# A change to a kernel

A Trainium2 kernel in Tile. Each change is traced through the code before it is run; then its result is given, and at the end why.

## The inputs

From the reference program:

~~~python
D_MODEL = 1024
BATCH = 1
SEQ = 1024
DEPTH = 1
GRID_W = 64
CTX_LEN = 256
N_HEADS = 8
HEAD_DIM = 64
ATTN_W = N_HEADS * HEAD_DIM
WIN_ROWS_MAX = 8
WIN_COLS = 16
FOURIER_GROUPS = 4
FOURIER_GROUP_DIM = 64
FOURIER_W = FOURIER_GROUPS * FOURIER_GROUP_DIM
CONV_W = 256
CONV_K = 31
N_BRANCHES = 3
NORM_EPS = 1e-6
IN_SIZES = (ATTN_W,) * 4 + (FOURIER_W,) * 2 + (CONV_W,) * 3 + (D_MODEL,) * N_BRANCHES
IN_W = sum(IN_SIZES)
kernel_name = 'hybrid_natten_fourier_conformer_prefix_block'
_drawn_inputs = setup_inputs
def setup_inputs(seed: int = 0) -> dict:
    key = jax.random.key(seed)
    ks = jax.random.split(key, 20)
    def nrm(k, shape, s):
        return jax.random.normal(k, shape, jnp.float32) * s
    return {
        'x': nrm(ks[0], (BATCH, SEQ, D_MODEL), 1.0),
        'c': nrm(ks[1], (BATCH, D_MODEL), 1.0),
        'ctx': nrm(ks[2], (BATCH, CTX_LEN, D_MODEL), 1.0),
        'c_ctx': nrm(ks[3], (D_MODEL,), 1.0),
        'w_mod': nrm(ks[4], (DEPTH, D_MODEL, 3 * D_MODEL), 0.5 * D_MODEL ** -0.5),
        'b_mod': nrm(ks[5], (DEPTH, 3 * D_MODEL), 0.01),
        'g_pre': 1.0 + nrm(ks[6], (DEPTH, D_MODEL), 0.02),
        'g_post': 1.0 + nrm(ks[7], (DEPTH, D_MODEL), 0.02),
        'w_in': nrm(ks[8], (DEPTH, D_MODEL, IN_W), D_MODEL ** -0.5),
        'rpb': nrm(ks[9], (DEPTH, N_HEADS, 2 * WIN_ROWS_MAX - 1, 2 * WIN_COLS - 1), 0.5),
        'w_four': nrm(ks[10], (DEPTH, FOURIER_W, FOURIER_W), FOURIER_W ** -0.5),
        'conv_dw': nrm(ks[11], (DEPTH, CONV_K, CONV_W), CONV_K ** -0.5),
        'conv_db': nrm(ks[12], (DEPTH, CONV_W), 0.01),
        'conv_ln_g': 1.0 + nrm(ks[13], (DEPTH, CONV_W), 0.02),
        'conv_ln_b': nrm(ks[14], (DEPTH, CONV_W), 0.01),
        'w_pw': nrm(ks[15], (DEPTH, CONV_W, CONV_W), CONV_W ** -0.5),
        'p_attn': nrm(ks[16], (DEPTH, ATTN_W, D_MODEL), ATTN_W ** -0.5),
        'p_four': nrm(ks[17], (DEPTH, FOURIER_W, D_MODEL), FOURIER_W ** -0.5),
        'p_conv': nrm(ks[18], (DEPTH, CONV_W, D_MODEL), CONV_W ** -0.5),
        'w_out': nrm(ks[19], (DEPTH, D_MODEL, D_MODEL), D_MODEL ** -0.5),
    }
def setup_inputs(seed=0):
    import zlib
    import numpy as np
    out = dict(_drawn_inputs(seed))
    spreads = {}
    factors = {'b_mod': 5.172,
     'g_pre': 6.523,
     'g_post': 25.982,
     'rpb': 5.323,
     'conv_db': 50.985,
     'conv_ln_g': 39.654,
     'conv_ln_b': 64.0}
    for name, (base, spread) in spreads.items():
        noise = np.random.default_rng([zlib.crc32(name.encode()), seed]).standard_normal(out[name].shape)
        drawn = base * np.exp(spread * noise) if base else spread * noise
        out[name] = jnp.asarray(drawn.astype(out[name].dtype))
    for name, factor in factors.items():
        out[name] = (out[name] * factor).astype(out[name].dtype)
    return out
~~~

## The kernel

This version passes the check below. Parts that the changes do not touch are left out, as marked.

~~~python
import math
from contextlib import ExitStack
import numpy as np
import concourse.bass as bass
import concourse.tile as tile
from concourse import mybir
from concourse._compat import with_exitstack
from concourse.masks import make_identity
F32 = mybir.dt.float32
F32R = mybir.dt.float32r
BF16 = mybir.dt.bfloat16
AF = mybir.ActivationFunctionType
ALU = mybir.AluOpType
PSUM = bass.MemoryType.PSUM
DRAM = bass.MemoryType.DRAM
P = 128
D = 1024
T = 1024
TC = 256
KT = D // P
EPS = 1e-6
OFF = 1.0e30
BIG = 3.0e38
GW = 64
ROWS = T // GW
CONV_K = 31
PADL = CONV_K // 2
RPB_R0 = 5
RPB_ROWS = 26
RPB_PITCH = 32
# ... lines 31 to 33 left out
COL_BSH, COL_BSC, COL_GPRE, COL_C, COL_DB, COL_LG, COL_LB, COL_DW = 0, 8, 16, 24, 40, 42, 44, 46
NCOL = COL_DW + 2 * CONV_K
def dap(ap, offset, dims):
    return bass.AP(tensor=ap.tensor, offset=ap.offset + offset, ap=dims)
def f32(ap):
    return ap.bitcast(F32)
@with_exitstack
def block_kernel(ctx: ExitStack, tc: tile.TileContext, x, ctxt, wmodp, wgate,
# ... lines 42 to 44 left out
    def after(later, earlier):
        tc.add_manual_dep(later.ins, earlier.ins.name,
                          mybir.DependencyInfo(mybir.DependencyClass.NoSync, mybir.DependencyReason.DATA),
                          reason="issue order")
    def pools(stack, **kw):
        return stack.enter_context(tc.tile_pool(reuse_waits="tile", **kw))
    dpool = ctx.enter_context(tc.tile_pool(name="dpool", bufs=1, space=DRAM))
    vd = dpool.tile([T + TC, D], F32, name="vd")
    fcd = dpool.tile([8, P, T], F32, name="fcd")
    thd = dpool.tile([16, P, T], F32, name="thd")
    wsd = dpool.tile([8, P, 1024], F32, name="wsd")
    cst = ctx.enter_context(tc.tile_pool(name="cst", bufs=1))
    wp = ctx.enter_context(tc.tile_pool(name="wp", bufs=2))
    hstack = ctx.enter_context(ExitStack())
    hp = pools(hstack, name="hp", bufs=1)
    colt = cst.tile([P, NCOL], F32, name="colt")
    sp.dma_start(colt, cols)
    ident = cst.tile([P, P], F32, name="ident")
    make_identity(nc, ident)
    mhalf = cst.tile([P, 1], F32, name="mhalf")
    pool.memset(mhalf, -0.5)
    ones = cst.tile([P, P], F32, name="ones")
    pool.memset(ones, 1.0)
    hb = cst.tile([P, 4], F32, name="hb")
    dve.tensor_scalar(out=hb, in0=colt[:, COL_LG:COL_LG + 4], scalar1=0.5, scalar2=None, op0=ALU.mult)
    hh = [hp.tile([P, T], F32R, tag=f"hh{k}", name=f"hh{k}") for k in range(KT)]
    hl = [hp.tile([P, T], F32R, tag=f"hl{k}", name=f"hl{k}") for k in range(KT)]
    def split(src, hi, lo, lo_eng=None):
        return act.copy(hi, src), (lo_eng or pool).tensor_tensor(out=lo, in0=src, in1=f32(hi), op=ALU.subtract)
    wq = []
    held = []
    state = {"raw": 0, "spl": 0, "grain": 2}
    def wreq(ap, k, n, parts=1, lo=None):
        wq.append([ap, k, n, None, None, None, parts, lo])
        return len(wq) - 1
    def emit_raw(i):
        while state["raw"] <= min(i, len(wq) - 1):
            e = wq[state["raw"]]
            t = wp.tile([P, e[1], e[2]], F32, tag="raw", bufs=2, name=f"raw{state['raw']}")
            sp.dma_start(t, e[0])
            e[3] = t
            state["raw"] += 1
    def emit_split(i):
        while state["spl"] <= min(i, len(wq) - 1):
# ... lines 89 to 94 left out
            e[4] = wp.tile([P, e[1], e[2]], F32R, tag="whi", name=f"whi{j}")
            e[5] = wp.tile([P, e[1], e[2]], F32R, tag="wlo", name=f"wlo{j}")
# ... lines 97 to 103 left out
    def wget(i):
        emit_split(i)
        emit_raw(i + 1)
        emit_split(i + 1)
        emit_raw(i + 2)
        return wq[i][4], wq[i][5]
    def wcol(c0, parts=1):
        return wreq(w_in[:, c0:c0 + P].rearrange("(k p) c -> p k c", p=P), KT, P, parts)
    def mm3(ps, wh, wl, mh, ml, start, stop, **kw):
        pe.matmul(ps, wh, mh, start=start, stop=False, **kw)
        pe.matmul(ps, wh, ml, start=False, stop=False, **kw)
        pe.matmul(ps, wl, mh, start=False, stop=stop, **kw)
    def tokens_half(pm, wh, wl, half):
        ps = pm.tile([P, 512], F32, tag="m", name="ps")
        s = slice(half * 512, half * 512 + 512)
        for k in range(KT):
            mm3(ps, wh[:, k], wl[:, k], hh[k][:, s], hl[k][:, s], k == 0, k == KT - 1)
            if (k + 1) % state["grain"] == 0 and k < KT - 1:
                yield None
        yield ps
    def run(gen):
        ps = None
        for v in gen:
            if v is not None:
                ps = v
        return ps
    def wv(ch, kk):
        return wreq(w_in[kk * 512:(kk + 1) * 512, V0 + ch * 256:V0 + ch * 256 + 256]
                    .rearrange("(k p) c -> p k c", p=P), 4, 256, 2, [pool, pool if (ch, kk) == (1, 1) else dve])
    def wdft(m, ch):
        return wreq(m[:, ch * 256:(ch + 1) * 256].rearrange("(k p) c -> p k c", p=P), 4, 256, 2, None)
# ... lines 135 to 152 left out
    i_p = [0] * 8
    plan = [["s0", "q1"], ["k2", "q2"], ["k3", "q3"], ["g2", "g3"]]
    for what in sum(plan, []) + ["s1"]:
        n = int(what[1])
# ... lines 157 to 181 left out
    H = (slice(0, 512), slice(512, 1024))
    def wide(tag, name):
        return wp.tile([P, KT, P], F32, tag=tag, name=name).rearrange("p k c -> p (k c)")
    sct = p0.tile([P, KT, 32], F32, name="sct")
    pool.memset(sct, 0.0)
    cth2 = p0.tile([P, 2 * KT], F32, name="cth2")
# ... lines 188 to 192 left out
    sel = p0.tile([P, 2], F32, name="sel")
# ... lines 194 to 200 left out
    mods = [cst.tile([P, 2, KT], F32, name=f"mods{v}") for v in range(2)]
    sv, av, svc, avc = mods[0][:, 0], mods[0][:, 1], mods[1][:, 0], mods[1][:, 1]
    def mod_load(a):
        for kk in range(KT // 2):
            t = wts[a, kk] = pz.tile([P, D], F32, tag="wmod", name="wt", bufs=8)
            sp.dma_start(t, wmodp[(a * KT // 2 + kk) * P:(a * KT // 2 + kk + 1) * P, :])
    def mod_rows(a):
        mps[a] = (ps0.tile([P, 512], F32, tag="c2_1", name="mps", bufs=1) if a < 2 else
                  pst0.tile([P, 512], F32, tag="tp", name="mps"))
        for k in range(KT):
            j = 32 * (k % 4)
            pe.matmul(mps[a][j:j + 32], sct[:, k], wts[a, k // 2][:, k % 2 * 512:k % 2 * 512 + 512],
                      start=k < 4, stop=k >= 4)
        r = mrow[a] = p0.tile([P, 512], F32, tag="mrow", name="mrow", bufs=1)
        act.copy(r, mps[a])
    def mod_cols(a):
        r = mrow[a]
        ps = pst0.tile([P, 4, 2], F32, tag="tp", name="mc")
        for q in range(4):
            pe.matmul(ps[:, q], r[:, q * P:(q + 1) * P], sel, start=True, stop=True)
        ks = slice(2 * a, 2 * a + 2)
        for v in range(2):
            dve.tensor_tensor(out=mods[v][:, :, ks], in0=ps.rearrange("p (s q) v -> p s q v", s=2)[:, :, :, v],
                              in1=colt[:, 0:2 * KT].rearrange("p (s k) -> p s k", s=2)[:, :, ks], op=ALU.add)
            dve.tensor_tensor(out=mods[v][:, 1, ks], in0=mods[v][:, 1, ks],
                              in1=colt[:, COL_GPRE + 2 * a:COL_GPRE + 2 * a + 2], op=ALU.mult)
    def norm_load(src, i, pl):
        xt = pl.tile([P, D], F32, tag=f"x{i}", name=f"x{i}")
        sp.dma_start(xt, src[i * P:(i + 1) * P, :])
        return xt
    def norm_scale(xt, pl, jp, jtag, eng=None):
        jk = jp.tile([P, D], F32, tag=jtag, name="sq", bufs=1)
        ms = pl.tile([P, 1], F32, tag="ms", name="ms", bufs=3)
# ... lines 234 to 236 left out
        else:
            ss = pl.tile([P, 1], F32, tag="ss", name="ss", bufs=3)
            act.activation(jk, xt, AF.Square, accum_out=ss)
            dve.tensor_scalar(out=ms, in0=ss, scalar1=1.0 / D, scalar2=EPS, op0=ALU.mult, op1=ALU.add)
        rs = pl.tile([P, 1], F32, tag="rs", name="rs", bufs=3)
# ... lines 242 to 246 left out
    def w0_load(k):
        w0[k] = [pz.tile([P, 384], F32, tag="w0r", name="wr", bufs=4)]
        sp.dma_start(w0[k][0], w_in[k * P:(k + 1) * P, CA0:CA0 + 384])
    def w0_split(k, lo=None):
        w0[k] += [pz.tile([P, 384], F32R, tag=f"w0{x}", name=f"w0{x}", bufs=4) for x in "hl"]
        split(*w0[k], lo)
    xT = {}
    def turn_bank(k, h):
        tag = {2: "c0_1", 3: "c1_1", 4: "c0_0", 5: "c1_0", 6: "c0_1", 7: "c1_1"}.get(k) if h == 0 else None
        return (ps0.tile([P, 512], F32, tag=tag, name="tp", bufs=1) if tag else
                pst0.tile([P, 512], F32, tag="tp", name="tp"))
    def turn_out(k, tp, eng):
        xT[k, 0] = p0.tile([P, 512], F32, name=f"xT{k}")
        if eng is act:
            act.copy(xT[k, 0], tp)
        else:
            dve.tensor_copy(xT[k, 0], tp)
    def turn(k, h, eng=None):
        tp = turn_bank(k, h)
        for i in range(4):
            pe.transpose(tp[:, i * P:(i + 1) * P], xts[h * 4 + i][:, k * P:(k + 1) * P], ident)
        if h == 0:
            turn_out(k, tp, eng)
        else:
            xT[k, h] = tp
            h_part(k, h)
    def h_part(k, h):
        src, t = xT[k, h], pz.tile([P, 512], F32, tag="h32", name="h32", bufs=3)
        act.activation(hh[k][:, H[h]], src, AF.Identity, scale=av[:, k:k + 1], bias=sv[:, k:k + 1])
        dve.tensor_scalar(out=t, in0=src, scalar1=av[:, k:k + 1], scalar2=sv[:, k:k + 1], op0=ALU.mult, op1=ALU.add)
        dve.tensor_tensor(out=hl[k][:, H[h]], in0=t, in1=f32(hh[k][:, H[h]]), op=ALU.subtract)
    def c_part(k, h):
        _, wh, wl = w0[k]
        if k == 0:
            for c in range(3):
                c_ps[c][h] = ps0.tile([P, 512], F32, tag=f"c{c}_{h}", name=f"c{c}_{h}", bufs=1)
# ... lines 283 to 290 left out
    def scales(i, eng=None):
        return norm_scale(xts[i], p0, p0 if eng is None else pz, "sq" if eng is None else "junk", eng)
# ... lines 293 to 388 left out
    UE, UW = 529, 1060
    u = [cv.tile([P, UW], F32, tag=f"u{c}", name=f"u{c}") for c in range(2)]
    cacc = [cva.tile([P, T + 2], F32, name=f"cacc{c}") for c in range(2)]
# ... lines 392 to 395 left out
    def glu(c, h, ca, cb):
        th = gt.tile([P, 512], F32, tag="gth", name="th")
        act.activation(th, cb, AF.Tanh, scale=0.5)
        dst = u[c].rearrange("p (r x) -> p r x", r=2)[:, :, 7 + 256 * h:263 + 256 * h]
        th, ca = (v.rearrange("p (x r) -> p r x", r=2) for v in (th, ca))
        dve.scalar_tensor_tensor(out=dst, in0=th, scalar=1.0, in1=ca, op0=ALU.add, op1=ALU.mult)
    dwt = colt[:, COL_DW:COL_DW + 2 * CONV_K]
    dve.tensor_scalar(out=dwt, in0=dwt, scalar1=0.5, scalar2=None, op0=ALU.mult)
    def wk(c, k):
        return dwt[:, c * CONV_K + k:c * CONV_K + k + 1]
    wsum2 = cv.tile([P, 2, 16], F32, name="wsum2")
# ... lines 407 to 410 left out
    cb_ = cv.tile([P, 512], F32, tag="cb_", name="cb_")
    def fir(acc, src, ws, n, first=None):
        for k, w in enumerate(ws):
            v = src[:, k:k + n]
            if k > 0:
                tc.keep_in_program_order(dve.scalar_tensor_tensor(
                    out=acc, in0=v, scalar=w, in1=acc, op0=ALU.mult, op1=ALU.add))
            elif first is None:
                dve.tensor_scalar(out=acc, in0=v, scalar1=w, scalar2=None, op0=ALU.mult)
            else:
                dve.scalar_tensor_tensor(out=acc, in0=v, scalar=w, in1=first, op0=ALU.mult, op1=ALU.subtract)
            yield
# ... lines 423 to 426 left out
        yield from fir(pa, ue, [wk(c, k) for k in range(0, CONV_K, 2)], 513)
        yield from fir(cb_, uo, [wk(c, k) for k in range(1, CONV_K, 2)], 512)
# ... lines 429 to 437 left out
    ca1 = [cv.tile([P, 512], F32, tag=f"ca1{h}", name=f"ca1{h}") for h in range(2)]
# ... lines 439 to 441 left out
    def conv_all():
        for c in range(2):
            yield from conv_gen(c)
    conv = conv_all()
    def taps(n):
        for _ in range(n):
            next(conv, None)
# ... lines 449 to 452 left out
    kctx = [kcp.tile([P, 2, TC], F32R, name=f"kctx{p}") for p in range(4)]
    bx = ExitStack()
    hcp = pools(bx, name="hcp", bufs=1)
    ch_ = [hcp.tile([P, TC], F32R, name=f"ch{k}") for k in range(KT)]
    cl_ = [hcp.tile([P, TC], F32R, name=f"cl{k}") for k in range(KT)]
    yf = [hcp.tile([P, T], F32, name=f"yf{m}") for m in range(2)]
    fa = pools(bx, name="fa", bufs=1)
    uts = [fa.tile([P, T], F32, tag=f"fold{c}", name=f"ut{c}") for c in range(2)]
# ... lines 461 to 465 left out
    def defer(n, f):
        if now[0] is None:
            f()
        else:
            later.append((now[0] + n, f))
    def put_k(dst, ps, s):
        for h_, (a, b) in enumerate(((0, 64), (64, 0))):
            act.activation(dst[a:a + 64, h_, s], ps[a:a + 64], AF.Copy, scale=-0.125)
            def low(h_=h_, a=a, b=b):
                dve.scalar_tensor_tensor(out=dst[b:b + 64, h_, s], in0=ps[a:a + 64], scalar=-0.125,
                                         in1=f32(dst[a:a + 64, h_, s]), op0=ALU.mult, op1=ALU.subtract)
            defer(1 + h_, low)
    def gate_tile(wi, pmx, tmp, pre, post):
        wh, wl = wget(wi)
        for h in range(2):
# ... lines 481 to 483 left out
            th = tmp.tile([P, 512], F32, tag="gth", name="th")
            act.activation(th, ps, AF.Tanh, scale=0.5)
            s = slice(h * 512, h * 512 + 512)
            def gate(th=th, ps=ps, s=s):
                dve.scalar_tensor_tensor(out=th, in0=th, scalar=1.0, in1=ps, op0=ALU.add, op1=ALU.mult)
                pool.tensor_tensor(out=post(s), in0=pre(s), in1=th, op=ALU.mult)
            defer(1, gate)
            yield
    def col_tile(wi, use):
        wh, wl = wget(wi)
        for h in range(2):
            for v in tokens_half(pm, wh, wl, h):
                if v is not None:
                    use(h, v)
                yield
    vcount = []
    def vtag():
        vcount.append(0)
        i = len(vcount) % 4
        return {"tag": "vs", "bufs": 2} if i < 2 else {"tag": ("e32", "o32")[i - 2], "bufs": 1}
    def value_part(ch, wi, tiles):
        wh, wl = wget(i_v[ch][wi])
        for t in range(10):
# ... lines 507 to 515 left out
            if wi == 1 and t % 2 == 1:
                for i in range(2):
                    vs = hb2["p"].tile([P, 2, 4, 64], F32R, **vtag(), name="vs")
# ... lines 519 to 523 left out
    def context_keys(p):
        wh, wl = wget(i_kc[p])
        ps = pm.tile([P, 256], F32, tag="m", name="ps")
        for k in range(KT):
            mm3(ps, wh[:, k], wl[:, k], ch_[k], cl_[k], k == 0, k == KT - 1)
            if k == 3:
                yield
        put_k(kctx[p], ps, slice(0, TC))
        yield
    def dft_part(ch, i, eo):
        wh, wl = wget(i_dft[ch][i])
        eo.append(pm.tile([P, 2, 256], F32, tag="m", name="eo"))
# ... lines 536 to 542 left out
        for m in range(2):
            pse, pso = eo[0][:, m], eo[1][:, m]
            es = b2.tile([P, 256], F32, tag="es", name="es")
# ... lines 546 to 554 left out
    def put_th(row):
        def use(h, v):
            th = gt.tile([P, 512], F32, tag="gth", name="th")
            act.activation(th, v, AF.Tanh, scale=0.5)
            sp.dma_start(thd[row][:, h * 512:h * 512 + 512], th)
        return use
    hb2 = {}
    def main_b():
# ... lines 563 to 565 left out
        for what in border:
            n = int(what[1])
            if what[0] == "v":
                if what[2] == "0":
                    tiles = [pm.tile([P, 2, 256], F32, tag="m", name="ps") for _ in range(5)]
# ... lines 571 to 583 left out
    def adv(n):
        for _ in range(n):
            next(main, None)
            tap["acc"] += tap["rate"]
            while tap["acc"] >= 1.0:
                tap["acc"] -= 1.0
                taps(1)
# ... lines 591 to 593 left out
    def ln_tile(what, i, dt=F32):
        return ln["p"].tile([P, 512], dt, tag=f"{what}{i % 2}", name=what)
    def pair_sum(i, v0, v1):
        t, hi, lo = ln_tile("oh", i), ln_tile("eh", i, F32R), ln_tile("el", i, F32R)
        dve.tensor_tensor(out=t, in0=v0, in1=v1, op=ALU.add)
        split(t, hi, lo, dve)
        return hi, lo
    def channel_norm():
        omat = ln["p"].tile([P, P], F32R, tag="h_bc", name="omat")
        act.activation(omat, ones, AF.Copy, scale=1.0 / 256.0)
        vs8 = cva.tile([P, 8], F32, name="vs8")
        rs8 = cva.tile([P, 8], F32, name="rs8")
# ... lines 606 to 610 left out
        for h, s in enumerate(halves):
            mean = pm.tile([P, 512], F32, tag="m", name="mean")
# ... lines 613 to 622 left out
        for h in range(2):
            pv_ = pm.tile([P, 4, 2], F32, tag="m", name="pv_")
# ... lines 625 to 637 left out
        for h, s in enumerate(halves):
            rsb.append(pm.tile([P, 512], F32, tag="m", name="rsb"))
            pe.matmul(rsb[h], ones, dgs[h], start=True, stop=True)
            zz.append([])
            for c in range(2):
# ... lines 643 to 650 left out
                zz[h].append([(cv if t[0] == "c" else ln["p"]).tile([P, 512], F32R, tag=t, name="zz") for t in p_])
# ... lines 652 to 654 left out
        yc = [cv.tile([P, UW], F32, tag=f"u{m}", name=f"yc{m}")[:, 0:T] for m in range(2)]
        for h in range(2):
            for m in range(2):
                ms = slice(m * P, (m + 1) * P)
                ps = pm.tile([P, 512], F32, tag="m", name="ps")
# ... lines 660 to 679 left out
    for k in range(KT):
        adv(1)
        tp = pt_.tile([P, 256], F32, tag="t", name="tp")
        for i in range(2):
            pe.transpose(tp[:, i * P:(i + 1) * P], cts[i][:, k * P:(k + 1) * P], ident)
        h32 = cz.tile([P, 256], F32, tag="h32", name="h32")
# ... lines 686 to 693 left out
    def half_load(src, shape, tag, bp, b2, rtag=None):
        r = b2.tile(shape, F32, tag=rtag or f"cr{tag}", name=f"r_{tag}", bufs=2 if rtag else 1)
        sp.dma_start(r, src)
        hi = bp.tile(shape, F32R, tag=f"h_{tag}", name=f"h_{tag}")
        lo = bp.tile(shape, F32R, tag=f"l_{tag}", name=f"l_{tag}")
        split(r, hi, lo)
        return hi, lo
# ... lines 701 to 703 left out
    ef, of, alt = [], [], []
    def fold(c):
        ut = uts[c]
        e32 = b2.tile([P, 512], F32, tag="e32", name="e32", bufs=1)
        o32 = b2.tile([P, 512], F32, tag="o32", name="o32", bufs=1)
# ... lines 709 to 713 left out
        eh, el = bp.tile([P, 512], F32R, tag=f"eh{c}", name=f"eh{c}"), bp.tile([P, 512], F32R, tag=f"el{c}", name=f"el{c}")
        oh, ol = bp.tile([P, 512], F32R, tag=f"oh{c}", name=f"oh{c}"), bp.tile([P, 512], F32R, tag=f"ol{c}", name=f"ol{c}")
# ... lines 716 to 719 left out
    def fold_alt(c):
        ut = uts[c]
        df = b2.tile([P, 512], F32, tag="e32", name="df", bufs=1)
        a32 = b2.tile([P, 2], F32, tag="a32", name="a32")
        pool.tensor_copy(a32[:, 0:1], ut[:, 512:513])
        dve.tensor_tensor(out=df, in0=ut[:, 0:T:2], in1=ut[:, 1:T:2], op=ALU.subtract)
        dve.tensor_reduce(out=a32[:, 1:2], in_=df, axis=mybir.AxisListType.X, op=ALU.add)
        ah, al = bp.tile([P, 2], F32R, name=f"ah{c}"), bp.tile([P, 2], F32R, name=f"al{c}")
        split(a32, ah, al)
        alt.append((ah, al))
# ... lines 730 to 736 left out
    for si, (bh_, bl_) in enumerate(((bch, bcl), (bsh, bsl))):
        for k in range(2):
            ps = pt_.tile([P, 256], F32, tag="t", name="ps")
            mm3(ps, bh_, bl_, wfh[:, k], wfl[:, k], True, True)
            hi = fa.tile([P, 256], F32R, name=f"wch{si}{k}")
            lo = fa.tile([P, 256], F32R, name=f"wcl{si}{k}")
# ... lines 743 to 747 left out
    for si, (f, nm) in enumerate(((ef, "a"), (of, "b"))):
        fh = fa.tile([P, 4, 256], F32R, tag="fold0" if si else "foldbh", name=f"{nm}h")
        fl = fa.tile([P, 4, 256], F32R, tag="fold1" if si else "foldbl", name=f"{nm}l")
        for n in range(4):
            ps = pt_.tile([P, 256], F32, tag="t", name="ps")
# ... lines 753 to 762 left out
    for m in range(2):
        ps = pt_.tile([P, 2], F32, tag="t", name="ps")
# ... lines 765 to 767 left out
        ed = bp.tile([P, 3], F32, name=f"ed{m}")
# ... lines 769 to 789 left out
    WJ = (24, 32, 32, 24)
    CJ = (0, 8, 24, 40)
    MJ = (0, 1, 1, 2)
    mk = a1.tile([P, 6, 384], BF16, name="mk")
    pool.dma_start(mk, masks)
    raws = {}
    def bias_base(p, a, h_, ty):
        t = a1.tile([P, 12, 32], F32, tag=f"braw{h_}{ty}", name="braw")
        off = (2 * p + h_) * RPB_ROWS * RPB_PITCH + (RPB_R0 - 4 * a) * RPB_PITCH - 8 * ty
        sp.dma_start(t.rearrange("p a b -> p (a b)"),
                     dap(rpbp, off, [[RPB_PITCH, 8], [1, 16], [1, 384]]))
        raws[h_, ty] = t
# ... lines 802 to 805 left out
    def k_tile(p):
        kst = a1.tile([P, 2, T], F32R, tag="kst", name="kst", bufs=2)
        wh, wl = wget(i_k[p])
        for h in range(2):
            for v in tokens_half(pm, wh, wl, h):
                if v is not None:
                    put_k(kst, v, slice(h * 512, h * 512 + 512))
                yield
        kv[p] = [kst, [], None]
    def q_tile(p):
        wh, wl = wget(i_q[p])
        for h in range(2):
            qd = a1.tile([P, 2, 2, 4, P], F32R, tag="qd", name="qd", bufs=3)
# ... lines 819 to 823 left out
                def dst(q0, hl_, h_, qd=qd):
                    return qd[q0:q0 + 64, hl_, h_, :, ::-1].rearrange("p j (r c) -> p j r c", r=8)
                def high(h_, src=src, dst=dst):
                    act.copy(dst(64 * h_, 0, h_), src[h_])
                def low(h_, src=src, dst=dst, qd=qd):
                    a, b = 64 * h_, 64 - 64 * h_
                    dve.tensor_tensor(out=dst(a, 1, h_), in0=src[h_], in1=f32(dst(a, 0, h_)), op=ALU.subtract)
                    sp.dma_start(f32(qd[b:b + 64, :, h_]), f32(qd[a:a + 64, :, h_]))
# ... lines 832 to 837 left out
        vc = a1.tile([P, 2, 256], F32R, tag="vc", name="vc", bufs=2)
        sp.dma_start(f32(vc), vd[T:T + TC, p * 256:(p + 1) * 256].rearrange("(b p) e -> p b e", p=P))
        kv[p][2] = vc
    def main_l():
        yield from k_tile(0)
        yield from q_tile(0)
        yield from k_tile(1)
# ... lines 845 to 848 left out
    scf = psc.tile([P, 3, 512], F32, name="scb").rearrange("p a b -> p (a b)")
    ao_stack = ExitStack()
    aop = pools(ao_stack, name="aop", bufs=1, side="right")
    attn = [aop.tile([P, T], F32, tag="attn", name="attn0", bufs=2)]
    ag = pools(ats, name="ag", bufs=2)
    a2 = pools(ats, name="a2", bufs=2)
    def s_tile(d):
        wh, wl = wget(i_s[d][2])
        for h in range(2):
            for v in tokens_half(pm, wh, wl, h):
                if v is not None:
                    th = ag.tile([P, 512], F32, tag="gth", name="th")
                    act.activation(th, v, AF.Tanh, scale=0.5)
                    sp.dma_start(thd[d][:, h * 512:h * 512 + 512], th)
                yield
    th3 = []
    def ga_tile(p):
        if p == 3:
            wh, wl = wget(i_ga[p])
            for h in range(2):
# ... lines 869 to 871 left out
                th = a2.tile([P, 512], F32, tag="th3", name="th3")
# ... lines 873 to 880 left out
    FILL = {"k": k_tile, "q": q_tile, "s": s_tile, "g": ga_tile}
    live = {}
    biases = [a2.tile([P, 640], F32, name=f"bias{h_}", bufs=1) for h_ in range(2)]
# ... lines 884 to 886 left out
    FULL = (lambda n: slice(384 - n, 640), lambda n: slice(0, TC + n))
    WIN = (lambda n: 0, lambda n: TC)
    CTX = (lambda n: n, lambda n: 0)
    def bias_add(p, a, j, h_):
        W = WJ[j]
        n = 12 * W
        dst = biases[h_][:, WB0[h_](n)].rearrange("p (r w) -> p r w", w=W)
        pool.tensor_tensor(out=dst, in0=mk[:, a * 3 + MJ[j], 0:n].rearrange("p (r w) -> p r w", w=W),
                           in1=raws[h_, min(j, 1)][:, :, 0:W], op=ALU.subtract)
        if j % 3 == 0 and (p, a) != (3, 1):
            bias_base(p + a, 1 - a, h_, j // 3)
    def scores(p, a, j, h_):
        kst, qds, vc = kv[p]
        W, C = WJ[j], CJ[j]
        n = 12 * W
        r0 = 4 * a
        if h_ == 0:
            vt = a2.tile([P, 3, 256], F32R, tag="vt", name="vt", bufs=3)
# ... lines 905 to 918 left out
    def exps(p, a, j, h_):
        n = 12 * WJ[j]
        pr = a2.tile([P, n + TC], F32, tag="pr", name="pr", bufs=3)
        mn = a2.tile([P, 1], F32, tag="mn", name="mn", bufs=3)
        sc = scf[:, 512 - n:512 + TC] if h_ == 0 else scf[:, 512 + TC:1024 + n]
        dve.tensor_tensor_reduce(out=pr, in0=sc, in1=biases[h_][:, FULL[h_](n)], scale=1.0, scalar=BIG,
                                 op0=ALU.add, op1=ALU.min, accum_out=mn)
        live["pr", p, a, j, h_] = pr, mn
    def expo(p, a, j, h_):
        pr, mn = live["pr", p, a, j, h_]
        sums = a2.tile([P, 1], F32, tag="sums", name="sums", bufs=3)
        act.activation(pr, pr, AF.Exp, scale=-1.0, bias=mn, accum_out=sums)
        live["pr", p, a, j, h_] = pr, sums
    def norm(p, a, j, h_):
        pr, sums = live["pr", p, a, j, h_]
        rc = a2.tile([P, 1], F32, tag="rc", name="rc", bufs=3)
        dve.reciprocal(rc, sums)
        dve.tensor_scalar(out=pr, in0=pr, scalar1=rc, scalar2=None, op0=ALU.mult)
    def bands(j):
        return ((P, 0, 5),) if WJ[j] == 32 else ((4 * WJ[j], 0, 3), (P, 3, 5))
    def turn(p, a, j, h_):
        n, kw = 12 * WJ[j], 4 * WJ[j]
        pr, _ = live.pop(("pr", p, a, j, h_))
        tp = ppt.tile([P, 8, P], F32, tag="tp", name="tp")
        for b in range(5):
            w0, c0 = WIN[h_](n), CTX[h_](n)
            src = pr[:, w0 + b * kw:w0 + (b + 1) * kw] if b < 3 else pr[:, c0 + (b - 3) * P:c0 + (b - 2) * P]
            pe.transpose(tp[0:(kw if b < 3 else P), b], src, ident)
        live["tp", p, a, j, h_] = tp
    def turn_hi(p, a, j, h_):
        tp = live.pop(("tp", p, a, j, h_))
        pt = a2.tile([P, 5, 2, P], F32R, tag="pt", name="pt")
        for q, b0, b1 in bands(j):
            act.copy(pt[0:q, b0:b1, 0], tp[0:q, b0:b1])
        live["pt", p, a, j, h_] = pt, tp
    def turn_lo(p, a, j, h_):
        pt, tp = live["pt", p, a, j, h_]
        for q, b0, b1 in bands(j):
            dve.tensor_tensor(out=pt[0:q, b0:b1, 1], in0=tp[0:q, b0:b1], in1=f32(pt[0:q, b0:b1, 0]),
                              op=ALU.subtract)
    def weighted(p, a, j, h_):
        vc = kv[p][2]
        kw = 4 * WJ[j]
        vt, (pt, _) = live["vt", p, a, j], live.pop(("pt", p, a, j, h_))
        if h_ == 0:
            live["pv"] = ppv.tile([P, 2, 2, P], F32, tag="pv", name="pv")
        o = live["pv"][:, h_].rearrange("p a b -> p (a b)")
        for b in range(5):
            vv = vt[0:kw, b, h_ * P:(h_ + 1) * P] if b < 3 else vc[:, b - 3, h_ * P:(h_ + 1) * P]
            mv = pt[0:(kw if b < 3 else P), b].rearrange("p a b -> p (a b)")
            pe.matmul(o, vv, mv, start=(b == 0), stop=(b == 4))
        live["o", p, a, j, h_] = o
    def swap(p, a, j, h_):
        if h_ == 0:
            live["t"] = (a2.tile([P, 256], F32, tag="pvs", name="s_"), a2.tile([P, 256], F32, tag="pvt", name="t_"))
        lo_, hi_ = ((64, 0), (0, 64))[h_]
        act.copy(live["t"][0][hi_:hi_ + 64], live["o", p, a, j, h_][lo_:lo_ + 64])
    def join(p, a, j, h_):
        s_, t_ = live["t"]
        o = live.pop(("o", p, a, j, h_))
        hi_ = (0, 64)[h_]
        dve.tensor_tensor(out=t_[hi_:hi_ + 64], in0=o[hi_:hi_ + 64], in1=s_[hi_:hi_ + 64], op=ALU.add)
        if h_ == 0:
            return
        dst = attn[p].rearrange("p (r c) -> p r c", c=GW)[:, 8 * a:8 * a + 8, 16 * j:16 * j + 16]
        pool.tensor_tensor(out=dst, in0=t_[:, 0:P][:, ::-1].rearrange("p (r c) -> p r c", c=16),
                           in1=t_[:, P:2 * P][:, ::-1].rearrange("p (r c) -> p r c", c=16), op=ALU.add)
# ... lines 986 to 988 left out
    def fill_pair(p):
        for what in plan[p]:
            yield from FILL[what[0]](int(what[1]))
    units = [(p, a, j, h_) for p in range(4) for a in range(2) for j in range(4) for h_ in range(2)]
    NU = len(units)
# ... lines 994 to 997 left out
    for i in range(NU + 4):
        n = i % 16
        if n == 0:
            for _ in cur:
                pass
            if i < NU:
                cur, left = fill_pair(i // 16), 16 * len(plan[i // 16])
                if i > 0:
                    attn.append(aop.tile([P, T], F32, tag="attn", name=f"attn{i // 16}", bufs=2))
# ... lines 1007 to 1011 left out
        def at(lag, f):
            if 0 <= i - lag < NU:
                f(*units[i - lag])
# ... lines 1015 to 1044 left out
    mgt = [mp.tile([P, 4, T], F32, name=f"mg{i}") for i in range(2)]
# ... lines 1046 to 1050 left out
    d2 = pools(d2s, name="d2", bufs=5)
    def tmp(name):
        return d2.tile([P, 512], F32, tag="tmp", name=name)
    def slot(i, name):
        return gp.tile([P, T], F32R, tag=f"g{i}", name=name)
# ... lines 1056 to 1062 left out
    MG = (6, 5, 4, 7, 3, 2, 1, 0)
    ts = {}
    def parts(k):
        return [[f32(v) for v in bop[i][k]] for i in ((1, 1), 1, (2, 1), (2, 2))]
    def h_sums(k):
        (b11, l11), (b12, l12), _, (b22, l22) = parts(k)
        for n in (1, 2, 3, 0):
            i = 4 * k + (n - 1) % 4
            ts[n, k] = mg[MG[i // 2]][:, H[i % 2]]
        t0, t1, t2, t3 = (ts[n, k] for n in range(4))
        dve.tensor_tensor(out=t0, in0=b12, in1=l12, op=ALU.add)
        dve.tensor_tensor(out=t2, in0=b22, in1=l22, op=ALU.add)
        dve.tensor_tensor(out=t1, in0=t0, in1=b11, op=ALU.subtract)
        dve.tensor_tensor(out=t1, in0=t1, in1=l11, op=ALU.subtract)
        dve.tensor_tensor(out=t3, in0=t2, in1=t0, op=ALU.subtract)
        dve.tensor_tensor(out=t2, in0=t2, in1=t1, op=ALU.subtract)
    def h_last(k):
        b21, l21 = parts(k)[2]
        t2 = ts[4, k] = ts[2, k]
        dve.tensor_tensor(out=t2, in0=b21, in1=t2, op=ALU.subtract)
        dve.tensor_tensor(out=t2, in0=t2, in1=l21, op=ALU.add)
    def h_split(n, *ks):
        for k in ks:
            split(ts[n, k], *bop[n][k], dve)
    ops = {}
    NP = len(pairs)
    def wtile(nm):
        return [wp.tile([P, KT, P], F32R, tag=t, name=nm) for t in ("whi", "wlo")]
    def put(n, name, src, hl_, j):
        dst = [v[:, 4 * j:4 * j + 4] for v in hl_]
        split(src, *dst, dve)
        ops[n, name] = dst
    def blocks(n):
        if n >= NP:
            c0, c1 = ((n - NP + 4 * i) * P for i in range(2))
            return (mgt[0][:, :, c0:c0 + P], mgt[1][:, :, c0:c0 + P],
                    mgt[0][:, :, c1:c1 + P], mgt[1][:, :, c1:c1 + P])
        r0, r1 = (wq[i][3] for i in pairs[n][2])
        return r0[:, 0:4], r0[:, 4:8], r1[:, 0:4], r1[:, 4:8]
    def prep_a(n):
        if n < NP:
            emit_raw(pairs[n][2][1])
        a11, a12, _, _ = blocks(n)
        c0 = wtile(f"c0{n}")
        put(n, "a11", a11, c0, 0)
        put(n, "a12", a12, c0, 1)
    def wsum(n, i):
        a11, a12, a21, a22 = blocks(n)
        i0, i1, op = ((a21, a22, ALU.add), (ops.get((n, 0)), a11, ALU.subtract), (a11, a21, ALU.subtract),
                      (a12, ops.get((n, 1)), ALU.subtract))[i]
        t = swp.tile([P, 512], F32, tag="sw", name=f"w{i}")
        t = t.rearrange("p (k c) -> p k c", k=4)
        dve.tensor_tensor(out=t, in0=i0, in1=i1, op=op)
        ops[n, i] = t
    def prep_b(n, which=(0, 1)):
        if (n, "c1") not in ops:
            ops[n, "c1"] = [slot(12 + i, f"c1{n}").rearrange("p (k c) -> p k c", k=8) for i in range(2)]
        for i in which:
            put(n, f"s{i + 1}", ops[n, i], ops[n, "c1"], i)
    def prep_c(n, which=(0, 1)):
        if (n, "c2") not in ops:
            ops[n, "c2"] = wtile(f"c2{n}")
        for i in which:
            put(n, f"s{3 + i}", ops[n, 2 + i], ops[n, "c2"], i)
    def prep_d(n):
        c3 = (slot(15 if n == 1 else 14, f"c3{n}") if n < NP else hp.tile([P, T], F32R, tag="hh7", name=f"c3{n}"))
        c3 = c3.rearrange("p (k c) -> p k c", k=8)
        c3 = c3[:, 0:4], c3[:, 4:8]
        put(n, "a22", blocks(n)[3], c3, 0)
    def raws(n):
        emit_raw(pairs[n - 1][2][1] + 2)
    def product(ps, n, a, b, start):
        ah, al = ops[n, a]
        for k in range(4):
            mm3(ps, ah[:, k], al[:, k], *(bop if n < NP else wop)[b][k], start and k == 0, k == 3, skip_group_check=True)
    def bank(name):
        return pm.tile([P, 512], F32, tag="m", name=name)
    def snap(n, ps, eng, name):
        t = tmp(name) if n < NP else d3.tile([P, 512], F32, name=name, **(dict(tag="tmp", bufs=2) if name == "s5" else dict(tag="c")))
        if eng is act:
            act.copy(t, ps)
        else:
            dve.tensor_copy(t, ps)
        return t
    def emit_th(row, h, src):
        th = d2.tile([P, 512], F32, tag="th", name="th", bufs=2)
        act.activation(th, src, AF.Tanh, scale=0.5)
        sp.dma_start(row[:, H[h]], th)
    def emit_gate(n, i, h, src):
        if n >= NP:
            pend.append((n, i, h, src))
            return
        kind, d, _ = pairs[n]
        s = H[h]
        if kind == "a":
            act.activation(mg[d + i][:, s], src, AF.Tanh, scale=0.5)
        elif kind == "s":
            emit_th(thd[d + i], h, src)
        else:
            th = d2.tile([P, 512], F32, tag="th", name="th", bufs=2)
            act.activation(th, src, AF.Tanh, scale=0.5)
            dve.scalar_tensor_tensor(out=th, in0=th, scalar=1.0, in1=src, op0=ALU.add, op1=ALU.mult)
            pool.tensor_tensor(out=mg[d + i][:, s], in0=mg[d + i][:, s], in1=th, op=ALU.mult)
            sp.dma_start(fcd[d + i][:, s], mg[d + i][:, s])
    def add(eng, a, b):
        eng.tensor_tensor(out=a, in0=a, in1=b, op=ALU.add)
        return a
    px = {}
    pend = []
    def step(n, what):
        if what == "p1":
            px[n, "x"] = bank("x")
            product(px[n, "x"], n, "a11", (1, 1), True)
            px[n, "s1"] = snap(n, px[n, "x"], act, "s1")
        elif what == "p2":
            px[n, "y"] = bank("y")
            product(px[n, "y"], n, "a12", (2, 1), True)
        elif what == "g2":
            emit_gate(n, 0, 0, add(dve, px[n, "s1"], px[n, "y"]))
        elif what == "p5":
            px[n, "z"] = bank("z")
            product(px[n, "z"], n, "s1", 1, True)
            if n > 0:
                px[n, "s5"] = snap(n, px[n, "z"], act, "s5")
        elif what == "p6":
            product(px[n, "x"], n, "s2", 2, False)
            px[n, "s2"] = snap(n, px[n, "x"], dve, "u2")
        elif what == "p7":
            product(px[n, "x"], n, "s3", 3, False)
            px[n, "u3"] = snap(n, px[n, "x"], dve, "u3")
        elif what == "g7":
            if n == 0:
                px[n, "s5"] = snap(n, px[n, "z"], act, "s5")
            emit_gate(n, 1, 1, add(dve, *(px[n, v] for v in (("s5", "u3") if n < NP else ("u3", "s5")))))
        elif what == "p3":
            if n == 0:
                px[n, "v"] = bank("v")
                product(px[n, "v"], n, "s4", (2, 2), True)
            else:
                product(px[n, "z"], n, "s4", (2, 2), False)
        elif what == "g3":
            t = add(dve, px[n, "s2"], px[n, "z"])
            if n == 0:
                t = add(dve, t, px[n, "v"])
            emit_gate(n, 0, 1, t)
        elif what == "p4":
            if n < NP:
                px[n, "w"] = bank("w")
                product(px[n, "w"], n, "a22", 4, True)
            else:
                product(px[n, "x"], n, "a22", 4, False)
                emit_gate(n, 1, 0, px[n, "x"])
        elif what == "g4":
            emit_gate(n, 1, 0, add(dve, px[n, "u3"], px[n, "w"]))
    allman = ExitStack()
    allman.enter_context(tc.manual_schedule(engines={
        mybir.EngineType.PE, mybir.EngineType.Activation, mybir.EngineType.DVE, mybir.EngineType.Pool,
        mybir.EngineType.SP}))
    def reg(i, h):
        emit_th(thd[12 + i], h, run(tokens_half(pm, *wf[i], h)))
    state["lo"] = dve
    emit_split(i_f[0])
    h_sums(0)
    h_sums(1)
    wf = [wget(w) for w in i_f]
    del state["lo"]
    reg(0, 1)
    h_sums(2)
    reg(0, 0)
    prep_a(0)
    h_sums(3)
    reg(1, 1)
    for i in (0, 1, 3, 2):
        wsum(0, i)
    h_split(2, 0, 1)
    reg(1, 0)
    prep_c(0, (1,))
    prep_d(0)
    raws(1)
    order = [8, 9, 10, 11, 14, 15, 0, 1, 2, 3, 12, 13, 4, 5, 6, 7]
    gh, gl = [], []
    def stack_load():
        for k in range(8):
            for t, s in zip((hh, hl), H):
                sp.dma_start(f32(t[k][:, H[0]]), fcd[k][:, s])
    def stack_in(*ks):
        for k in ks:
            gh.append(slot(order[2 * k], f"gh{k}"))
            gl.append(slot(order[2 * k + 1], f"gl{k}"))
        for t, s in zip((hh, hl), H):
            for k in ks:
                split(f32(t[k][:, H[0]]), gh[k][:, s], gl[k][:, s], dve)
    def go(n, *what):
        for w in what:
            step(n, w)
    go(0, "p1", "p2")
    h_split(2, 2, 3)
    prep_b(0, (1,))
    go(0, "p3")
    prep_a(1)
    h_split(1, 0, 1, 2, 3)
    prep_b(0, (0,))
    prep_c(0, (0,))
    go(1, "p1", "p2")
    go(0, "g2")
    h_split(3, 0, 1)
    go(0, "p6")
    h_split(3, 2, 3)
    wsum(1, 0)
    wsum(1, 1)
    go(0, "p5")
    prep_b(1, (1, 0))
    go(0, "p7")
    wsum(1, 2)
    wsum(1, 3)
    prep_d(1)
    raws(2)
    go(1, "p6", "g2")
    prep_c(1)
    prep_a(2)
    h_last(0)
    go(1, "p5")
    wsum(2, 0)
    wsum(2, 1)
    h_last(1)
    go(0, "g3")
    go(1, "p7")
    prep_b(2, (1, 0))
    go(0, "g7")
    go(1, "p3")
    h_split(4, 0, 1)
    go(2, "p1", "p2")
    go(1, "g3")
    h_last(2)
    h_last(3)
    go(1, "g7")
    h_split(4, 2, 3)
    for r in (6, 7, 4, 5, 0, 1):
        sp.dma_start(mg[r], fcd[r])
    go(2, "p6", "g2")
    wsum(2, 2)
    wsum(2, 3)
    go(2, "p5")
    prep_c(2)
    go(0, "p4")
    prep_d(2)
    raws(3)
    go(0, "g4")
    go(1, "p4", "g4")
    go(2, "p7")
    prep_a(3)
    go(2, "p4", "g7", "g4")
    for i in range(4):
        wsum(3, i)
    prep_d(3)
    prep_b(3)
    raws(4)
    go(2, "p3", "g3")
    prep_c(3)
    for n in range(3, NP):
        more = n + 1 < NP
        go(n, "p1", "p2", "g2")
        if more:
            prep_a(n + 1)
            wsum(n + 1, 0)
            wsum(n + 1, 1)
        else:
            stack_load()
        go(n, "p4")
        if more:
            prep_d(n + 1)
        else:
            stack_in(0, 1, 2)
        go(n, "p6")
        if more:
            wsum(n + 1, 2)
            wsum(n + 1, 3)
            raws(n + 2)
        else:
            stack_in(3)
            state["lo"] = dve
            emit_split(i_p[0])
        go(n, "p5")
        if more:
            prep_b(n + 1)
        else:
            stack_in(4)
        go(n, "p7", "g7", "g4")
        if not more:
            stack_in(5)
        go(n, "p3", "g3")
        if more:
            prep_c(n + 1)
    stack_in(6, 7)
    hslot = [f"h{c}{k}" for k in range(KT) for c in "hl"]
    def hw(i, name):
        return hp.tile([P, T], F32, tag=hslot[i], name=name)
    wr = {}
    def load_blocks(j):
        for b in range(4):
            wr[b, j] = hw(2 * b + j, f"wr{b}{j}")
            r0 = (b // 2) * 512 + j * 256
            sp.dma_start(wr[b, j].rearrange("p (k c) -> p k c", k=2),
                         w_out[r0:r0 + 256, (b % 2) * 512:(b % 2) * 512 + 512].rearrange("(k p) c -> p k c", p=P))
    def wt(n, j, eng):
        i0, i1 = ((1, 0), (3, 4), (3, 1), (2, 5))[n]
        wr[4 + n, j] = wr[1, j] if n == 2 else hw((8, 10, None, 6)[n] + j, f"wt{n}{j}")
        eng.tensor_tensor(out=wr[4 + n, j], in0=wr[i0, j], in1=wr[i1, j], op=ALU.subtract)
    def wstore(n):
        for j in range(2):
            sp.dma_start(wsd[2 * n + j], wr[4 + n, j])
    WB = (0, 2, 4, 5, 6, 3, 7)
    WK = ((1, 1), (2, 1), 1, 2, 3, (2, 2), 4)
    WD = ((2, 3), (6, 7), (0, 1), (10, 11), (4, 5), (12, 13), (8, 9),
          (4, 5), (6, 7), (0, 1), (2, 3), (8, 9), (10, 11), (14, 15))
    WL = {8: 8, 9: 9, 10: 10, 11: 11, 12: 14}
    wop = {k: [None] * 4 for k in WK}
    wld = {}
    def wload(i):
        b, j = WB[i // 2], i % 2
        r0 = (b // 2) * 512 + j * 256
        t = wld[i] = (gp.tile([P, T], F32, tag=f"g{WL[i]}", name=f"wl{i}") if i in WL else
                      wp.tile([P, T], F32, tag="raw", name=f"wl{i}", bufs=2))
        sp.dma_start(t.rearrange("p (k c) -> p k c", k=2),
                     w_out[r0:r0 + 256, (b % 2) * 512:(b % 2) * 512 + 512].rearrange("(k p) c -> p k c", p=P)
                     if b < 4 else wsd[2 * (b - 4) + j].rearrange("p (k c) -> p k c", k=2))
    def wsplit(i, lo=None):
        b, j = WB[i // 2], i % 2
        v = [hp.tile([P, T], F32R, tag=hslot[t], name=f"wo{i}") if i < 7 else slot(t, f"wo{i}") for t in WD[i]]
        split(wld[i] if i in wld else wr[b, j], *v, lo or dve)
        for k in range(2):
            wop[WK[i // 2]][2 * j + k] = tuple(t[:, H[k]] for t in v)
    csil = cst.tile([P, KT], F32, name="csil")
    cth = cst.tile([P, KT], F32, name="cth")
    gacc = hw(14, "gacc")
    gate = {}
    gws, grow = {}, []
    def gw_load(k):
        if k < 8:
            t = gws[k] = hw((12, 13, 15)[k % 3], "gw")
            sp.dma_start(t, wgate[k * P:(k + 1) * P, :])
    def gate_rows(k):
        if k == 0:
            act.activation(cth, colt[:, COL_C:COL_C + KT], AF.Tanh, scale=0.5)
            dve.scalar_tensor_tensor(out=csil, in0=cth, scalar=1.0, in1=colt[:, COL_C:COL_C + KT],
                                     op0=ALU.add, op1=ALU.mult)
            dve.tensor_scalar(out=gacc, in0=gws[0], scalar1=csil[:, 0:1], scalar2=None, op0=ALU.mult)
        else:
            dve.scalar_tensor_tensor(out=gacc, in0=gws[k], scalar=csil[:, k:k + 1], in1=gacc,
                                     op0=ALU.mult, op1=ALU.add)
            if k > 0:
                gw_load(k + 2)
    def grow_load():
        for i in range(2):
            grow.append(hw(12 + i, "grow"))
            sp.dma_start(grow[i], dap(rows2, i * D, [[0, P], [1, D]]))
    def gate_end():
        ggb = gate["ggb"] = hw(15, "ggb")
        for s in H:
            ps = bank("ps")
            pe.matmul(ps, ones, gacc[:, s], start=True, stop=True)
            dve.scalar_tensor_tensor(out=ggb[:, s], in0=ps, scalar=0.5, in1=grow[0][:, s], op0=ALU.mult, op1=ALU.add)
            pool.tensor_tensor(out=ggb[:, s], in0=ggb[:, s], in1=grow[1][:, s], op=ALU.mult)
    thq = {}
    def th_load(d):
        for h in range(2):
            for b in (1, 2):
                t = thq[d, b, h] = tmp("th") if b == 1 else swp.tile([P, 512], F32, tag="sw", name="th")
                sp.dma_start(t, thd[d + 8 * (b == 1)][:, H[h]])
# ... lines 1432 to 1446 left out
    def side(d, h):
# ... lines 1448 to 1476 left out
        if (d, h) == (7, 0):
            wload(7)
            c0 = wtile("c0o")
            put(NP, "a11", mgt[0][:, :, 0:P], c0, 0)
            put(NP, "a12", mgt[1][:, :, 0:P], c0, 1)
            wsum(NP, 2)
        for i in WS.get((d, h), ()):
            wsplit(i)
    WS = {(4, 0): (0,), (4, 1): (1,), (5, 0): (2,), (5, 1): (3,), (6, 0): (4,), (6, 1): (5,), (7, 0): (6,)}
# ... lines 1486 to 1492 left out
    ssum = cst.tile([P, 16], F32, name="ssum")
    yrow, vrow = {}, {}
    def flush():
        while pend:
            emit_out(*pend.pop(0))
    xts = {}
    def x_load(n):
        for i in range(2):
            t = xts[n, i] = wp.tile([P, D], F32, tag="raw", name="xt", bufs=2)
            r = (n - NP + 4 * i) * P
            sp.dma_start(t, x[r:r + P, :])
    def emit_out(n, i, h, src):
        t = n - NP + 4 * i
        ggb = gate["ggb"]
        first = (t, 1 - h) not in yrow
        ss = ssum[:, 2 * t + h:2 * t + h + 1]
        sq = d3.tile([P, 512], F32, tag="tmp", name="sq", bufs=2)
        act.activation(sq, src, AF.Square, accum_out=ss)
        if first:
            v = vrow[t] = d3.tile([P, 1], F32, tag="v", name="v", bufs=4)
# ... lines 1513 to 1517 left out
        if (i, h) == (1, 0):
            y = yrow[t, h] = d3.tile([P, 512], F32, tag="c", name="y")
            dve.tensor_tensor(out=y, in0=src, in1=ggb[:, H[h]], op=ALU.mult)
        elif (n, i, h) == (NP + 3, 0, 1):
            y = yrow[t, h] = swp.tile([P, 512], F32, tag="sw", name="y")
# ... lines 1523 to 1530 left out
        rs = d3.tile([P, 1], F32, tag="rs", name="rs", bufs=2)
        pool.tensor_tensor(out=rs, in0=v, in1=mhalf, op=ALU.pow)
        xt = xts[n, i]
        for s, y in ((H[v], yrow[t, v]) for v in (1 - h, h)):
            dve.scalar_tensor_tensor(out=xt[:, s], in0=y, scalar=rs, in1=xt[:, s], op0=ALU.mult, op1=ALU.add)
            sp.dma_start(out[t * P:(t + 1) * P, s], xt[:, s])
    n = NP
    wsum(n, 0)
    go(n, "p1")
    prep_b(n, (0,))
    wsum(n, 1)
    wsplit(7)
    prep_b(n, (1,))
    go(n, "p2", "g2")
    wsplit(8)
    go(n, "p5")
# ... lines 1547 to 1560 left out
    prep_a(n + 1)
    go(n, "p3", "g3")
    wsum(n + 1, 2)
    prep_b(n + 1)
    wsum(n + 1, 3)
    flush()
    go(n, "g7")
    go(n, "p4")
    prep_c(n + 1)
    go(n + 1, "p1")
    prep_d(n + 1)
    for n in range(NP + 1, NP + 4):
        more = n + 1 < NP + 4
        go(n, "p2", "p6", "g2")
        flush()
        x_load(n)
        if more:
            prep_a(n + 1)
            wsum(n + 1, 0)
# ... lines 1580 to 1582 left out
        flush()
        if more:
            prep_b(n + 1)
            wsum(n + 1, 2)
            wsum(n + 1, 3)
        go(n, "g7")
        if more:
            go(n, "p3", "g3")
            prep_c(n + 1)
        else:
            flush()
            go(n, "p3", "g3")
        flush()
        go(n, "p4")
        if more:
            prep_d(n + 1)
            go(n + 1, "p1")
        else:
            flush()
# ... lines 1602 to 1605 left out
def _masks():
    m = np.full((P, 6, 384), OFF, np.float32)
    for a in range(2):
        for jt, (j, W, C) in enumerate(((0, 24, 0), (1, 32, 8), (3, 24, 40))):
            v = m[:, a * 3 + jt, :12 * W].reshape(8, 16, 12, W)
            for r in range(8):
                rs = min(max(8 * a + r - 4, 0), ROWS - 8) - 4 * a
                for c in range(16):
                    cs = min(max(16 * j + c - 8, 0), GW - 16) - C
                    v[7 - r, 15 - c, rs:rs + 8, cs:cs + 16] = 0.0
    return m
def _constants():
    n = np.arange(512)
    ph = 2.0 * np.pi * ((n[:, None] * n[None, :]) % 1024) / 1024.0
    d = np.arange(64)
    pd = 2.0 * np.pi * ((d[:, None] * d[None, :]) % 64) / 64.0
    bc, bs = np.zeros((P, P)), np.zeros((P, P))
    for i in range(2):
        s = slice(64 * i, 64 * i + 64)
        bc[s, s], bs[s, s] = np.cos(pd) / 256.0, np.sin(pd) / 256.0
    return [a.astype(np.float32) for a in (bc, bs, np.cos(ph), np.sin(ph))]
def kernel(**inputs):
# ... lines 1628 to 1630 left out
    def col(v, n):
        return v.reshape(n, P).T
# ... lines 1633 to 1651 left out
    for name, a in arrays.items():
        a = np.ascontiguousarray(a)
        feed[f"in_{name}_dram"] = a
        aps.append(nc.dram_tensor(f"in_{name}_dram", a.shape, mybir.dt.from_np(a.dtype), kind="ExternalInput").ap())
    o = nc.dram_tensor("out_0_dram", (T, D), F32, kind="ExternalOutput").ap()
# ... lines 1657 to 1661 left out
~~~

## The check

Each version is built for the chip and then run in the instruction-level simulator with its race detector on. The run must end, and the outputs must be finite and agree with the reference within bounds. A version can fail by a data race, a semaphore race, a deadlock, NaN or inf, wrong values, a read of memory that it has not written, or a refusal by the build. The simulator fills memory that was never written with NaN and refuses most reads of bytes that still belong to an earlier tile. Tile gives a tile its slot at its first write; tiles of one tag take their slots in the order in which the code first writes them, while other ready work may be reordered; a deadlock over slots is found when the kernel is built.

## Change 1, to the kernel above

~~~diff
--- before.py
+++ after.py
@@ -1186,7 +1186,7 @@
                 px[n, "s5"] = snap(n, px[n, "z"], act, "s5")
         elif what == "p6":
             product(px[n, "x"], n, "s2", 2, False)
-            px[n, "s2"] = snap(n, px[n, "x"], dve, "u2")
+            px[n, "s2"] = snap(n, px[n, "x"], dve if n < NP else act, "u2")
         elif what == "p7":
             product(px[n, "x"], n, "s3", 3, False)
             px[n, "u3"] = snap(n, px[n, "x"], dve, "u3")
@@ -1266,6 +1266,7 @@
     go(1, "p1", "p2")
     go(0, "g2")
     h_split(3, 0, 1)
+    h_last(0)
     go(0, "p6")
     h_split(3, 2, 3)
     wsum(1, 0)
@@ -1278,25 +1279,24 @@
     prep_d(1)
     raws(2)
     go(1, "p6", "g2")
+    h_last(1)
     prep_c(1)
     prep_a(2)
-    h_last(0)
     go(1, "p5")
     wsum(2, 0)
     wsum(2, 1)
-    h_last(1)
     go(0, "g3")
+    h_last(2)
     go(1, "p7")
     prep_b(2, (1, 0))
+    go(1, "p3")
+    go(2, "p1", "p2")
+    h_split(4, 0, 1)
     go(0, "g7")
-    go(1, "p3")
-    h_split(4, 0, 1)
-    go(2, "p1", "p2")
+    h_last(3)
     go(1, "g3")
-    h_last(2)
-    h_last(3)
+    h_split(4, 2, 3)
     go(1, "g7")
-    h_split(4, 2, 3)
     for r in (6, 7, 4, 5, 0, 1):
         sp.dma_start(mg[r], fcd[r])
     go(2, "p6", "g2")
@@ -1317,11 +1317,13 @@
     prep_d(3)
     prep_b(3)
     raws(4)
-    go(2, "p3", "g3")
+    go(2, "p3")
+    go(3, "p1")
+    go(2, "g3")
     prep_c(3)
     for n in range(3, NP):
         more = n + 1 < NP
-        go(n, "p1", "p2", "g2")
+        go(n, "p2", "g2")
         if more:
             prep_a(n + 1)
             wsum(n + 1, 0)
@@ -1350,7 +1352,10 @@
         go(n, "p7", "g7", "g4")
         if not more:
             stack_in(5)
-        go(n, "p3", "g3")
+        go(n, "p3")
+        if more:
+            go(n + 1, "p1")
+        go(n, "g3")
         if more:
             prep_c(n + 1)
     stack_in(6, 7)
~~~

### Trace

1. The hunks in diff order.
   - `step`, "p6": for n >= NP the drain of bank x into "u2" (`d3` tag "c") moves from DVE to ACT.
   - `h_last(0)` moves up, before `go(0, "p6")`. It uses `ts[2, 0]` in `mg` and `bop[(2, 1)]`.
   - `h_last(1)` moves up before `prep_c(1)`, and `h_last(2)` to just after `go(0, "g3")`.
   - `go(1, "p3")`, `go(2, "p1", "p2")` and `h_split(4, 0, 1)` now precede `go(0, "g7")`. `h_last(3)` follows it, and `h_split(4, 2, 3)` now precedes `go(1, "g7")`. This touches PSUM tag "m" and the `d2` tag "tmp".
   - `go(3, "p1")` is hoisted between p3 and g3 of pair 2, and the loop drops "p1".
   - The loop tail issues `go(n + 1, "p1")` between p3 and g3.

2. The drain on ACT. `snap` has `if eng is act: act.copy(t, ps)`; with n >= NP, `t` is an F32 SBUF tile of [128, 512] and `ps` one F32 bank. The Trainium skill states that ScalarE reads PSUM, so the operands are legal. The same tile is stored under `px[n, "s2"]`, and "g3" reads that name afterwards. Does p7 write bank x before the copy has read it? Both name the same tile, so Tile orders the matmul after the copy. Closed.

3. The `h_last` moves. `h_last(k)` reads `ts[2, k]`, `b21` and `l21`, and writes `ts[2, k]` under the alias `ts[4, k]`. Could it overwrite `ts[2, k]` before its split? `h_split(2, 0, 1)` comes before `prep_c(0, (1,))`, and `h_split(2, 2, 3)` right after `go(0, "p1", "p2")`; every new place is later. `h_split(4, 0, 1)` follows `h_last(0)` and `h_last(1)`, and `h_split(4, 2, 3)` follows `h_last(2)` and `h_last(3)`. The values of `ts[4, k]` are therefore right when split. Where `bop[4]` lives is on left-out lines, so its slot sharing is not judged.

4. The reorder around `go(0, "g7")`. The pool is `d2 = pools(d2s, name="d2", bufs=5)`, and `tmp` gives `d2.tile([P, 512], F32, tag="tmp", name=name)`: five slots. `allman` puts PE, ACT, DVE, Pool and SP under `manual_schedule`, so each engine issues in the order of the code. A sixth live tile must wait for a release.

5. Does the old order stay within five? By hand, for pairs 0 to 2:
   - p1 of 0: s1_0. p1 of 1: s1_1. g2 of 0 ends s1_0.
   - p6 of 0: u2_0. p7 of 0: u3_0. p6 of 1: u2_1. g2 of 1 ends s1_1.
   - p5 of 1, as n > 0: s5_1. Live: u2_0, u3_0, u2_1, s5_1, four.
   - g3 of 0 ends u2_0. p7 of 1: u3_1. Live: u3_0, u2_1, s5_1, u3_1, four.
   - g7 of 0, where `if n == 0:` takes the late snap: s5_0, five. Its gate ends s5_0, back to four.
   - p1 of 2: s1_2, five. g3 of 1 then ends u2_1, and g7 of 1 ends s5_1.

   The peak is exactly five, consistent with the passing code.

6. The new order from the same point. After `go(0, "g3")` and `go(1, "p7")` the live tiles are u3_0, u2_1, s5_1 and u3_1. `go(1, "p3")` takes no "tmp" tile, since for n = 1 it only adds into bank z. `go(2, "p1", "p2")` then writes s1_2, the fifth. Next `go(0, "g7")` runs `px[n, "s5"] = snap(n, px[n, "z"], act, "s5")`, which needs a sixth.

7. Can any of the five be released before that snap? Their last readers:
   - u3_0: `add(dve, px[n, "u3"], px[n, "w"])` and its gate in `go(0, "g4")`, far later.
   - u2_1: `go(1, "g3")`, two lines after `go(0, "g7")`.
   - s5_1: `go(1, "g7")`.
   - u3_1: `go(1, "g7")`, then `go(1, "g4")`.
   - s1_2: `go(2, "p6", "g2")`.

   The earliest is u2_1. Its `add` on DVE stands after `go(0, "g7")`, whose own DVE `add` reads s5_0. s5_0 is written by the ACT copy that waits for the slot. Thus the ACT copy waits for u2_1's release, the release waits for the DVE add of g3 of pair 1, and that add stands behind the DVE add of g7 of pair 0, which waits for the ACT copy. The consumer of u2_1 after the add is also behind the stuck copy on ACT. The ring is closed.

8. Could another engine break the ring? PE is not in it, and Pool and SP write no "tmp" tile here. Could s5_0 do without a slot? `snap` for n < NP always calls `tmp(name)`. Could u2_0 still count as free space? Its slot was already the one left for u3_1 or s1_2: five slots, five live tiles, whichever slot each holds. `allman` makes ScalarE and VectorE issue in the order of the code, so neither engine can pass its blocked instruction.

9. PSUM at this point: z0, z1, x2 and y2 are live, while v0 ended at g3 and x1 at p7 of pair 1. The bank count of `pm` is on a left-out line, so it is not summed; the finding does not need it.

10. The hoisted `go(3, "p1")`. s1_3 joins u2_2 only, as u3_0, u3_1, s5_2 and u3_2 ended at g4 of 0, g4 of 1, g7 of 2 and g4 of 2. "a11" of pair 3 comes from `prep_a(3)` earlier. In the loop tail `prep_a(n + 1)` likewise precedes p1, and `if more:` keeps n + 1 below NP. With p3 before p1 on PE, `prep_c(n + 1)` finds its c2 predecessor already read. Closed.

11. Weighing. The drain on ACT, the `h_last` moves and the hoisted p1 close on the printed lines. The sixth "tmp" tile in `go(0, "g7")` does not: five slots are held by tiles whose last readers all stand later on engines already blocked. This holds under the fixed order and involves no timing, so the forecast is a slot deadlock found when the kernel is built, before any value is computed.

Verdict before the run: it deadlocks (chance of passing: 3 in 100).

### Result

The version deadlocked.

~~~text
DeadlockException: Deadlock detected!
Tile s5_6133 (needed by I-6134, InstTensorCopy from kernel.py::1143) is waiting for a slot of tag 'tmp' of pool 'd2' (bufs=5); all of that tag's slots are held by s1_6114, s5_6056, u2_6023, u3_5998, u3_6081.
If the tiles on a line above must be live at the same time, raise bufs= for their tag or give some of them another tag.
  line 1662, in kernel: with tile.TileContext(nc) as tc:
~~~

## Trying a fix

Steps 6 and 7 found this: s5_6133 is pair 0's late snap; the five holders are s1_6114 of pair 2, s5_6056, u2_6023 and u3_6081 of pair 1, and u3_5998 of pair 0. The snap must precede pair 2's p1.

~~~diff
--- before.py
+++ after.py
@@ -1291,7 +1291,7 @@
     prep_b(2, (1, 0))
     go(1, "p3")
+    go(0, "g7")
     go(2, "p1", "p2")
     h_split(4, 0, 1)
-    go(0, "g7")
     h_last(3)
     go(1, "g3")
~~~

With four tiles live, the late s5 becomes the fifth and ends with its gate before pair 2's s1 takes that place, so five slots suffice. Bank z of pair 0 also ends earlier. The hoisted p1 of later pairs adds only s1 beside u2. The remaining risk is the ACT drain in the output section, whose "c" slots rest on left-out lines, and the placement of bop[4]; both are likely harmless. Chance of passing: 88 in 100.

The patched version passed the check.

The run confirms that five slots suffice in this order, though it was not made on a chip. The patch cures the fault and keeps TensorE's order, since `go(0, "g7")` issues no matmul. It gives up placing that step behind pair 2's s1 snapshot and `h_split(4, 0, 1)`. "The snap must precede pair 2's p1" is too strong: ending any holder earlier also frees a slot. The forecast guessed at left-out lines for "c" and `bop[4]`; neither was tested alone.

## Why change 1 failed

The deciding rule is that a new tile of a full tag waits for a holder's release, and that this wait never ends when the release of every holder stands behind the waiting write in the engines' fixed order. It comes from the message and from `manual_schedule`, which lists DVE and Activation. Before the change `go(0, "g7")` stood ahead of `go(2, "p1", "p2")`, so the late s5 had come and gone before pair 2's s1 took its slot.

On a chip. The build stops while the instructions are being ordered, so no program exists and nothing reaches a chip.

The trace in hindsight. Steps 5 to 7 decided it: five live tiles, a sixth wanted in `go(0, "g7")`, and the earliest release queued behind it. The message lists the same five holders.

Steps 8 and 10 hold: Pool and SP write no "tmp" tile at this point, and at the hoisted `go(3, "p1")` only s1_3 and u2_2 are live.

Step 9 left the PSUM banks unsummed, but the printed order bounds them. The kernel before the change needs five banks at once when `go(0, "p5")` writes z0: x0, v0, x1, y1 and z0. It passed, so the four banks that step 9 names had room in the failing order too. The home of `bop[4]` is still on left-out lines, but its splits and the moved `h_last` calls passed in the patched version.

To carry over. When a step is moved under a fixed engine order, count the live tiles of each tag concerned at each new tile's first write against `bufs`. Where the tag is full, find whether any holder's release can still come without the waiting write.
